# A change to a kernel

A Trainium2 kernel in Tile. Each change is traced through the code before it is run; then its result is given, and at the end why.

## The inputs

From the reference program:

~~~python
D_MODEL = 2048
BATCH = 1
SEQ = 256
DEPTH = 1
GRID_W = 64
D_MIX = D_MODEL
NH_A = 4
DH_A = D_MIX // 2 // NH_A
W_A = NH_A * DH_A
NH_B = 8
DH_B = (D_MIX - W_A) // NH_B
W_B = NH_B * DH_B
CHUNK = 64
WIN_ROWS_MAX = 8
WIN_COLS = 16
D_FF = ((8 * D_MODEL // 3 + 255) // 256) * 256
CONV_W = 3
N_MOD = 6
N_GATES = 4 * NH_A
IN_SIZES = (W_A, W_A, W_A, W_A, N_GATES, W_B, W_B, W_B)
IN_COLS = sum(IN_SIZES)
IN_SPLITS = tuple(int(s) for s in np.cumsum(IN_SIZES)[:-1])
EPS = 1e-6
DEPTH_2 = 2
N_MIXERS = 2
N_A = (DEPTH_2 + N_MIXERS - 1) // N_MIXERS
N_B = DEPTH_2 // N_MIXERS
NORM_EPS = 1e-6
SGU_BLOCK = 128
SGU_WIDTH = 2 * D_MODEL
SGU_GROUPS = 16
SGU_GROUP_DIM = SGU_WIDTH // SGU_GROUPS
MLA_HEADS = 16
Q_LORA_RANK = 448
KV_LORA_RANK = 512
QK_NOPE_DIM = 128
QK_ROPE_DIM = 64
V_HEAD_DIM = 128
MLA_WIDTH = MLA_HEADS * V_HEAD_DIM
ROPE_THETA = 10000.0
Q_BLOCK = 128
_drawn_inputs = setup_inputs
def setup_inputs(seed=0):
    out = dict(first_inputs(seed))
    for name, value in second_inputs(seed + 1).items():
        if name != "x":
            out[name + "_2"] = value
    return out
def setup_inputs(seed=0):
    import zlib
    import numpy as np
    out = dict(_drawn_inputs(seed))
    spreads = {}
    factors = {'g_norm1': 8.0,
     'g_head_a': 8.0,
     'rpb': 8.0,
     'g_norm2': 8.0,
     'conv_b': 8.0,
     'ada_b_2': 3.246,
     'post_g_2': 2.752,
     'sgu_norm_g_2': 6.012,
     'sgu_b_s_2': 5.077,
     'mla_q_norm_g_2': 8.0,
     'mla_kv_norm_g_2': 3.817}
    for name, (base, spread) in spreads.items():
        noise = np.random.default_rng([zlib.crc32(name.encode()), seed]).standard_normal(out[name].shape)
        drawn = base * np.exp(spread * noise) if base else spread * noise
        out[name] = __import__('jax').numpy.asarray(drawn.astype(out[name].dtype))
    for name, factor in factors.items():
        out[name] = (out[name] * factor).astype(out[name].dtype)
    return out
~~~

## The kernel

This version passes the check below. Parts that the changes do not touch are left out, as marked.

~~~python
from contextlib import ExitStack
import numpy as np
import concourse.bass as bass
import concourse.tile as tile
from concourse import mybir
from concourse._compat import with_exitstack
F32 = mybir.dt.float32
F32R = mybir.dt.float32r
AF = mybir.ActivationFunctionType
ALU = mybir.AluOpType
AX = mybir.AxisListType
PSUM = bass.MemoryType.PSUM
P = 128
S = 256
NB = 2
D = 2048
KD = D // P
DFF = 5632
KF = DFF // P
NCOL = 1024
KSUB = 2
UNITS = ((0, 1), (1, 1)) + tuple((k, 2) for k in range(2, 16, 2))
CHUNKS = ((0, 1), (1, 1), (2, 2), (4, 2), (6, 4), (10, 6))
LOOK = 2
DIRECT = 10
PIN = True
FILL = 0.0
DELAY = 1
ZB = 4
ZFROM = 0
ZSTEPS = 1
EPS = 1e-6
EXP_SET = "natural_log_exp_and_others"
C_ID, C_UP, C_LO, C_WIN, C_COS, C_SIN, C_REV, C_ALL = 0, 128, 256, 384, 448, 512, 576, 704
class Pinned:
    def __init__(self, tc, engine, state):
        self.tc, self.engine, self.state = tc, engine, state
    def __getattr__(self, name):
        f = getattr(self.engine, name)
        def call(*args, **kw):
            traced = self.tc.nc.cur_bb.bb.instructions
            n = len(traced)
            r = f(*args, **kw)
            if self.state["on"]:
                last = self.state["last"]
                for i in traced[n:]:
                    key = str(i.engine)
                    if key in last:
                        self.tc.add_manual_dep(i, last[key], ORDER, reason="order")
                    last[key] = i.name
            return r
        return call
ORDER = mybir.DependencyInfo(mybir.DependencyClass.NoSync, mybir.DependencyReason.DATA)
def constants():
    c = np.zeros((P, C_ALL), np.float32)
    r = np.arange(P)
    c[:, C_ID:C_ID + P] = np.eye(P)
    c[:, C_UP:C_UP + P] = r[:, None] <= r[None, :]
    c[:, C_LO:C_LO + P] = r[:, None] >= r[None, :]
    col = np.arange(64)
    first = np.clip(col - 8, 0, 48)[::-1]
    inside = (col[None, :] >= first[:, None]) & (col[None, :] < first[:, None] + 16)
    c[:, C_REV:C_REV + P] = np.kron(np.eye(2), np.eye(64)[::-1])
    c[:, C_WIN:C_WIN + 64] = np.tile(np.where(inside, 0.0, 1e30), (2, 1))
    inv = np.float32(10000.0) ** (-np.arange(0, 64, 2, dtype=np.float32) / np.float32(64))
    ang = (np.arange(S, dtype=np.float32)[:, None] * inv[None, :]).astype(np.float32)
    for b in range(NB):
        c[:, C_COS + 32 * b:C_COS + 32 * b + 32] = np.cos(ang[b * P:(b + 1) * P])
        c[:, C_SIN + 32 * b:C_SIN + 32 * b + 32] = np.sin(ang[b * P:(b + 1) * P])
    return c
@with_exitstack
def net(ctx: ExitStack, tc: tile.TileContext, I, out: bass.AP, until=None):
    nc = tc.nc
    pin = {"on": False, "last": {}}
    V, A, T, SY = (Pinned(tc, e, pin) for e in (nc.vector, nc.scalar, nc.tensor, nc.sync))
    G = nc.gpsimd
    def pinned(on):
        pin["on"] = on
        pin["last"].clear()
    def pool(name, bufs=1, stack=ctx, **kw):
        return stack.enter_context(tc.tile_pool(name=name, bufs=bufs, **kw))
    keep = pool("keep")
    wp = pool("wp")
    sm = pool("sm")
    ps = pool("ps", space=PSUM)
    def mm_bank():
        return ps.tile([P, 512], F32, tag="mm", name="mm", bufs=4)
    def at_bank():
        return ps.tile([P, 512], F32, tag="at", name="at", bufs=2)
    def ms_bank():
        return ps.tile([P, 512], F32, tag="ms", name="ms", bufs=2)
    def small(n, tag, bufs=4):
        return sm.tile([P, n], F32, tag=tag, name=tag, bufs=bufs)
    st_pool = [None]
    def stage8():
        return st_pool[0].tile([P, NB, NCOL], F32, tag="b8", name="b8", bufs=1)
    def stage4():
        return st_pool[0].tile([P, NB, 512], F32, tag="b4", name="b4", bufs=2)
    def scratch_hT():
        return keep.tile([P, 4, D], F32, tag="hT", name="scr")
    def w512(tag="w512", bufs=4):
        return sm.tile([P, 512], F32, tag=tag, name=tag, bufs=bufs)
    s1 = ctx.enter_context(ExitStack())
    s1m = pool("s1m", stack=s1)
    f8 = st_pool[0] = pool("f8", stack=s1)
    def slot(tag, shape, name, dt=F32):
        return f8.tile(shape, dt, tag=tag, name=name, bufs=1)
    A.preload_act_table_set(EXP_SET)
    cst = keep.tile([P, C_ALL], F32, name="cst")
    vecT = keep.tile([P, 352 + 32], F32, name="vecT")
    x = keep.tile([P, NB, D], F32, name="x")
    ones = keep.tile([P, P], F32, name="ones")
    mhalf = keep.tile([P, 8], F32, name="mhalf")
    adaT = keep.tile([P, 12, KD], F32, name="adaT")
    biasT = keep.tile([P, 12, KD], F32, name="biasT")
    cond = keep.tile([P, 2 * KD], F32, name="cond")
    mods = keep.tile([P, 5, KD], F32, name="mods")
    ident = cst[:, C_ID:C_ID + P]
    flip = cst[:, C_REV:C_REV + P]
    ones_r = keep.tile([P, P], F32R, name="ones_r")
    V.memset(ones, 1.0)
    V.tensor_copy(ones_r, ones)
    V.memset(mhalf, -0.5)
    rows = slot("f0", [P, 16, P], "rows")
    brows = rows[0:96, 4:6]
    G.memset(rows[:, 0:4], 0.0)
    SY.dma_start(out=rows[0:16, 3, :], in_=I["c"].rearrange("o (k p) -> (o k) p", p=P))
    SY.dma_start(out=rows[16:32, 3, :], in_=I["c_2"].rearrange("o (k p) -> (o k) p", p=P))
    SY.dma_start(out=cst, in_=I["cst"])
    def fm(name, row0, blk, n, width=P, src=None):
        src = I[name] if src is None else src
        SY.dma_start(out=rows[row0:row0 + n, blk, 0:width], in_=src)
    flat = lambda n, p=P: I[n].rearrange("o (k p) -> (o k) p", p=p)
    def load_first():
        SY.dma_start(out=brows[:, 0, :], in_=flat("b_ada"))
        fm("g_norm1", 0, 0, 16, src=flat("g_norm1"))
        fm("g_norm2", 16, 0, 16, src=flat("g_norm2"))
        fm("pre_g_2", 32, 0, 32, src=flat("pre_g_2"))
        fm("g_head_a", 64, 0, 8, src=flat("g_head_a"))
    def load_second():
        SY.dma_start(out=brows[:, 1, :], in_=flat("ada_b_2"))
        cw = I["conv_w"][0].rearrange("j (k p) -> (j k) p", p=P)
        fm("cw", 0, 1, 128, src=cw[0:128])
        fm("cw", 0, 2, 4, src=cw[128:132])
        fm("cb", 4, 2, 44, src=flat("conv_b"))
    def load_third():
        fm("pg", 48, 2, 32, src=flat("post_g_2"))
        fm("ng", 80, 2, 16, src=I["sgu_b_s_2"][0])
        fm("kv", 96, 2, 4, src=flat("mla_kv_norm_g_2"))
        fm("qn", 100, 2, 4, width=112, src=flat("mla_q_norm_g_2", 112))
    def transpose_first():
        pt = ms_bank()
        T.transpose(pt[:, 0:96], brows[:, 0, :], ident[0:96, 0:96])
        T.transpose(pt[:, 96:168], rows[0:72, 0, :], ident[0:72, 0:72])
        V.tensor_copy(biasT[:, 0:6, :].rearrange("p s k -> p (s k)"), pt[:, 0:96])
        V.tensor_copy(vecT[:, 0:72], pt[:, 96:168])
    def transpose_rest():
        pt = ms_bank()
        T.transpose(pt[:, 0:96], brows[:, 1, :], ident[0:96, 0:96])
        T.transpose(pt[:, 96:224], rows[:, 1, :], ident)
        T.transpose(pt[:, 224:328], rows[0:104, 2, :], ident[0:104, 0:104])
        V.tensor_copy(biasT[:, 6:12, :].rearrange("p s k -> p (s k)"), pt[:, 0:96])
        V.tensor_copy(vecT[:, 112:344], pt[:, 96:328])
    def vec(r0, n, blk=0):
        base = (0, 112, 240)[blk] + r0
        return vecT[:, base:base + n]
    pc = ms_bank()
    T.transpose(pc[:, 0:32], rows[0:32, 3, :], ident[0:32, 0:32])
    cT = small(32, "s32")
    V.tensor_copy(cT, pc[:, 0:32])
    e32 = small(32, "s32")
    A.activation(e32, cT, AF.Exp, scale=-1.0)
    V.tensor_scalar(out=e32, in0=e32, scalar1=1.0, scalar2=None, op0=ALU.add)
    V.reciprocal(e32, e32)
    V.tensor_mul(cond, cT, e32)
    def raw_tile():
        return wp.tile([P, KSUB * NCOL], F32, tag="raw", name="raw", bufs=4)
    ada_sets = [("w_ada", 0, j, 0) for j in range(6)] + [("ada_w_2", l, j, 16) for l in range(2) for j in range(3)]
    def ada_products(sets, c0, width, new_raw):
        wn, l, j, k0 = ada_sets[sets[0]]
        ns = len(sets)
        acc = wp.tile([P, NCOL], F32, tag="acc", name="acc", bufs=2)[:, 0:ns * width]
        kpp = KSUB * NCOL // (ns * width)
        src = I[wn][l, :, j * D:(j + ns) * D].rearrange("(k p) (s n) -> p k s n", p=P, s=ns)[:, :, :, c0:c0 + width]
        for kp in range(KD // kpp):
            raw = new_raw()
            for s in range(ns):
                SY.dma_start(out=raw.rearrange("p (k s n) -> p k s n", k=kpp, s=ns)[:, :, s],
                             in_=src[:, kp * kpp:(kp + 1) * kpp, s])
            for k in range(kpp):
                kb = kp * kpp + k
                cs = cond[:, k0 + kb:k0 + kb + 1]
                rk = raw[:, k * ns * width:(k + 1) * ns * width]
                if kb == 0:
                    V.tensor_scalar(out=acc, in0=rk, scalar1=cs, scalar2=None, op0=ALU.mult)
                else:
                    V.scalar_tensor_tensor(out=acc, in0=rk, scalar=cs, in1=acc, op0=ALU.mult, op1=ALU.add)
                if kb < KD - 1:
                    yield "load" if k == kpp - 1 else "product"
        return acc
    def ada_fold(acc):
        pf = ms_bank()
        nb = acc.shape[1] // P
        for b in range(nb):
            T.matmul(pf[:, b:b + 1], lhsT=acc[:, b * P:(b + 1) * P], rhs=ones[:, 0:1], start=True, stop=True)
        return pf[:, 0:nb]
    def ada_store(pf, sets, c0):
        ns, s0 = len(sets), sets[0]
        nb = pf.shape[1] // ns
        cs = slice(c0 // P, c0 // P + nb)
        V.tensor_tensor(out=adaT[:, s0:s0 + ns, cs], in0=pf.rearrange("p (s n) -> p s n", s=ns),
                        in1=biasT[:, s0:s0 + ns, cs], op=ALU.add)
    def ada_unit(si, c0):
        steps = ada_products([si], c0, NCOL, raw_tile)
        while True:
            try:
                if next(steps) == "load":
                    yield
            except StopIteration as done:
                ada_store(ada_fold(done.value), [si], c0)
                yield
                return
    def ada_gen():
        for si in range(2, len(ada_sets)):
            for half in range(2):
                yield from ada_unit(si, half * NCOL)
    ada = ada_gen()
    ada_state = {"done": 0, "credit": 0.0}
    def ada_step():
        try:
            next(ada)
            ada_state["done"] += 1
        except StopIteration:
            pass
    def ada_until(nsets):
        while ada_state["done"] < (nsets - 2) * 16:
            ada_step()
    def stage(total, rate, first=5.0, last=7.0):
        ada_state.update(rate=rate, at=0.0, first=first, last=total - last, credit=0.0)
    def tick(amount):
        ada_state["at"] += amount
        if ada_state["first"] <= ada_state["at"] <= ada_state["last"]:
            ada_state["credit"] += amount * ada_state["rate"]
            while ada_state["credit"] >= 1.0:
                ada_state["credit"] -= 1.0
                ada_step()
    def per_load(nn):
        return 4 if nn <= 512 else 2
    def load_piece(W, ks, i, m, n0, nn):
        r0, pr = ks[i]
        raw = raw_tile()[0:pr, 0:m * nn]
        SY.dma_start(out=raw.rearrange("p (k n) -> p k n", k=m),
                     in_=W[r0:r0 + m * pr, n0:n0 + nn].rearrange("(k p) n -> p k n", p=pr))
        return raw
    def split(src):
        pr, n = src.shape
        hi = wp.tile([P, NCOL], F32R, tag="hi", name="hi", bufs=3)[0:pr, 0:n]
        lo = wp.tile([P, NCOL], F32R, tag="lo", name="lo", bufs=3)[0:pr, 0:n]
        A.copy(hi, src)
        V.tensor_tensor(out=lo, in0=src, in1=hi.bitcast(F32), op=ALU.subtract)
        return hi, lo
    def products(hi, lo, kb0, acts, nn, nb, banks, first, last):
        pr = hi.shape[0]
        for b in range(NB):
            bs = slice(b * P, (b + 1) * P)
            for k, (xh, xl) in enumerate(acts):
                for w, a, st, sp in ((hi, xh, kb0 + k == first, False), (lo, xh, False, False),
                                     (hi, xl, False, kb0 + k == last)):
                    for c in range(nn // nb):
                        T.matmul(banks[b][c][:, 0:nb], lhsT=a[0:pr, bs], rhs=w[:, k * nn + c * nb:k * nn + (c + 1) * nb],
                                 start=st, stop=sp)
    def products_direct(w, kb0, acts, nn, nb, banks, first, last):
        pr = w.shape[0]
        for b in range(NB):
            for k, a in enumerate(acts):
                for c in range(nn // nb):
                    T.matmul(banks[b][c][:, 0:nb], lhsT=a[0:pr, b * P:(b + 1) * P],
                             rhs=w[:, k * nn + c * nb:k * nn + (c + 1) * nb], start=kb0 + k == first, stop=kb0 + k == last)
    def piece(W, ks, i, m, n0, nn, nb, banks, lhs, gi, first, last):
        raw = load_piece(W, ks, i, m, n0, nn)
        u = max(1, per_load(nn) // KSUB)
        for k0 in range(0, m, u):
            ku = min(u, m - k0)
            hi, lo = split(raw[:, k0 * nn:(k0 + ku) * nn])
            acts = [lhs(i + k0 + k, gi) for k in range(ku)]
            products(hi, lo, i + k0, acts, nn, nb, banks, first, last)
        tick(m * nn / (KSUB * NCOL))
    def new_banks(nn, nb):
        return [[mm_bank() for _ in range(nn // nb)] for _ in range(NB)]
    def side_banks():
        return [[at_bank()] for _ in range(NB)]
    def stream_steps(W, ks, groups, lhs, evac):
        for gi, (n0, nn, nb) in enumerate(groups):
            banks = new_banks(nn, nb)
            per = per_load(nn)
            for i in range(0, len(ks), per):
                piece(W, ks, i, min(per, len(ks) - i), n0, nn, nb, banks, lhs, gi, 0, len(ks) - 1)
                if i + per < len(ks):
                    yield
            evac(gi, n0, banks)
            yield
    def stream(*args):
        for _ in stream_steps(*args):
            pass
    def kblocks(rows_, p=P):
        return [(i * p, p) for i in range(rows_ // p)]
    def cgroups(c0, n, width=512, nb=512):
        return [(c0 + i * width, width, nb) for i in range(n // width)]
    def split_lhs(spool, srcT, order=None, pair=None):
        have = {}
        def get(i, gi):
            if i % 2 == 0:
                kb = order[i] if order else i
                if pair is None:
                    h = spool.tile([P, 2, S], F32R, tag="sh", name="sh", bufs=3)
                    l = spool.tile([P, 2, S], F32R, tag="sl", name="sl", bufs=3)
# ... lines 317 to 325 left out
    def row_bc(cols, dst):
        n = cols.shape[1]
        ch = sm.tile([P, 2, n], F32R, tag="ch", name="ch", bufs=2)
        V.tensor_copy(ch[:, 0], cols)
        V.tensor_tensor(out=ch[:, 1], in0=cols, in1=ch[:, 0].bitcast(F32), op=ALU.subtract)
        for c in range(0, n, 4):
            pt = ms_bank()
            for part in range(2):
                dg = sm.tile([P, 512], F32R, tag="w512", name="dg", bufs=4)
# ... lines 335 to 339 left out
    def row_load(src, n0, n, dst):
        SY.dma_start(out=dst, in_=bass.AP(tensor=src.tensor, offset=n0, ap=[[0, P], [1, n]]))
    def rsqrt_mean(dst, sums, n, width):
        V.tensor_scalar(out=dst, in0=sums, scalar1=1.0 / n, scalar2=EPS, op0=ALU.mult, op1=ALU.add)
        G.tensor_tensor(out=dst, in0=dst, in1=mhalf[:, 0:width], op=ALU.pow)
    def ssq_acc(src, acc):
        j = w512("junk", 1)
        A.activation(j[:, 0:src.shape[-1]], src, AF.Square, accum_out=acc)
    def fold(parts):
        s = small(2, "s2")
        V.tensor_reduce(out=s, in_=parts, axis=AX.X, op=ALU.add)
        return s
    def to_hT(r, a, b, hh, hl, chunks=tuple((4 * c, 4) for c in range(4))):
        for k0, kn in chunks:
            xs = sm.tile([P, NB, 512], F32, tag="xs", name="xs", bufs=2)
# ... lines 355 to 372 left out
    def new_hT():
        h = keep.tile([P, 2, KD, S], F32R, tag="hT", name="hT")
        return h[:, 0], h[:, 1]
    def scale_plus_one(dst, sc, g):
        V.scalar_tensor_tensor(out=dst, in0=sc, scalar=1.0, in1=g, op0=ALU.add, op1=ALU.mult)
    def evac_tm(banks, dst, nb=512, scale=None):
        for t in range(NB):
            for c, bk in enumerate(banks[t]):
                d = dst[:, t, c * nb:(c + 1) * nb]
                if scale is not None:
                    A.mul(d, bk[:, 0:nb], scale)
                elif c % 2:
                    V.tensor_copy(d, bk[:, 0:nb])
                else:
                    A.copy(d, bk[:, 0:nb])
    def transpose_pair(src, col, width=P, perm=None):
        pt = ms_bank()
        for k in range(2):
            for t in range(NB):
                T.transpose(pt[0:width, k * S + t * P:][:, :P], src[:, t, col + k * width:][:, :width], perm or ident)
        return pt
    def finish(t):
        with ExitStack():
            for b in range(NB):
                SY.dma_start(out=out[0, b * P:(b + 1) * P, :], in_=t[:, b, :])
    raws = [0]
    def head_raw():
        raws[0] += 1
        return slot(f"h{raws[0] % 3}", [P, KSUB * NCOL], "hraw")
# ... lines 402 to 404 left out
    def load_x():
        for t in range(NB):
            SY.dma_start(out=x[:, t, :], in_=I["x"][0, t * P:(t + 1) * P, :])
        load_first()
        transpose_first()
        parts = small(8, "ssq")
        for t in range(NB):
            for c in range(4):
                ssq_acc(x[:, t, c * 512:(c + 1) * 512], parts[:, t * 4 + c:t * 4 + c + 1])
        rsqrt_mean(r1, fold(parts.rearrange("p (t c) -> p t c", t=NB)), D, 2)
    def unit_cost(ui):
        return 16 * (0.1 + UNITS[ui][1] * 0.27)
    accs = {}
    def unit_products(ui):
        k0, kn = UNITS[ui]
        accs[ui] = yield from ada_products([0, 1], k0 * P, kn * P, head_raw)
    def unit_scaled(ui):
        k0, kn = UNITS[ui]
        xs = sm.tile([P, NB, 256], F32, tag="xs", name="xs", bufs=2)
        for t in range(NB):
            V.tensor_scalar(out=xs[:, t, 0:kn * P], in0=x[:, t, k0 * P:(k0 + kn) * P], scalar1=r1[:, t:t + 1],
                            scalar2=None, op0=ALU.mult)
        return xs
    def unit_folds(ui, xs):
        k0, kn = UNITS[ui]
        pf = ada_fold(accs.pop(ui))
        pt = ms_bank()
        for k in range(kn):
            for t in range(NB):
                T.transpose(pt[:, k * S + t * P:][:, :P], xs[:, t, k * P:(k + 1) * P], ident)
        return pf, pt
    def unit_modulates(ui, pf, pt):
        k0, kn = UNITS[ui]
        qs = slice(k0, k0 + kn)
        ada_store(pf, [0, 1], k0 * P)
        scale_plus_one(mods[:, 0, qs], adaT[:, 1, qs], vec(0, 16)[:, qs])
        h3 = hf[:, k0 % 8:k0 % 8 + kn, :] if k0 < DIRECT else w512().rearrange("p (k s) -> p k s", k=2)[:, 0:kn]
        for k in range(kn):
            A.activation(h3[:, k, :], pt[:, k * S:(k + 1) * S], AF.Identity,
                         scale=mods[:, 0, k0 + k:k0 + k + 1], bias=adaT[:, 0, k0 + k:k0 + k + 1])
        A.copy(hh[:, qs, :], h3)
        return h3
    def unit_ends(ui, h3):
        k0, kn = UNITS[ui]
        V.tensor_tensor(out=hl[:, k0:k0 + kn, :], in0=h3, in1=hh[:, k0:k0 + kn, :].bitcast(F32), op=ALU.subtract)
    W = I["w_in"][0]
    env = {}
    SLOTS = {"vb": "f0", "va": "f0", "qaT": "f1", "kaT": "h0", "catA": "h0", "catB": "h1", "kbT": "h2", "hA": "h2",
             "qbT": "h3"}
    def fm_tile(name):
        if name not in env:
            env[name] = slot(SLOTS[name], [P, 8, S], name)
        return env[name]
    def tm_tile(name):
        return slot(SLOTS[name], [P, NB, NCOL], name)
    def lhs_h(i, gi):
        return hh[:, i, :], hl[:, i, :]
    def to_fm(st, name, first, n, scale=None, perm=None):
        dstT = fm_tile(name)
        for k in range(0, n, 2):
            pt = transpose_pair(st, k * P, perm=perm)
            dst = dstT[:, first + k:first + k + 2, :].rearrange("p k s -> p (k s)")
            if scale is not None:
                A.mul(dst, pt, scale)
            else:
                (A.copy if k % 4 else V.tensor_copy)(dst, pt)
    def evac_fm(name, first=0):
        def go(gi, n0, banks):
            st = stage4()
            evac_tm(banks, st)
            to_fm(st, name, first + 4 * gi, 4)
        return go
    QS_B = -P ** -0.5
    pinned(PIN)
    first = unit_products(0)
    next(first)
    load_x()
    for _ in first:
        pass
    unit_ends(0, unit_modulates(0, *unit_folds(0, unit_scaled(0))))
    load_second()
    load_third()
    kb_s = [stage4(), stage4()]
    qk_s = slot("f1", [P, 2, NB, 512], "qk")
    qb_s, ka_s = qk_s[:, 0], qk_s[:, 1]
    vb_s = []
    def vb_tile():
        if not vb_s:
            vb_s.append(tm_tile("vb"))
        return vb_s[0]
    def kb_done():
        for c in range(2):
            to_fm(kb_s[c], "kbT", 4 * c, 4)
    sets = {"A": [(5136, NCOL, lambda c: kb_s[c], kb_done),
                  (4624, 512, lambda c: qb_s, lambda: to_fm(qb_s, "qbT", 4, 4, QS_B, flip))],
            "B": [(6160, NCOL, lambda c: vb_tile()[:, :, c * 512:(c + 1) * 512], lambda: None),
                  (1024, 512, lambda c: ka_s, lambda: to_fm(ka_s, "kaT", 0, 4))]}
    slots = []
    for ci, (k0, kn) in enumerate(CHUNKS):
        for turn, s_ in enumerate("BA" if ci % 2 else "AB"):
            opens = turn == 1 or ci == 0
            closes = turn == 0 or ci == len(CHUNKS) - 1
            for g, (n0, nn, dst, done) in enumerate(sets[s_]):
                per, u = per_load(nn), per_load(nn) // KSUB
                for i in range(k0, k0 + kn, per):
                    m = min(per, k0 + kn - i)
                    for kk in range(0, m, u):
                        ku = min(u, m - kk)
                        slots.append(dict(g=(s_, g), n0=n0, nn=nn, dst=dst, done=done, i=i, m=m, kk=kk, ku=ku,
                                          first=k0 if opens else -1, last=k0 + kn - 1 if closes else -1,
                                          opens=opens and i + kk == k0, closes=closes and i + kk + ku == k0 + kn,
                                          final=ci == len(CHUNKS) - 1, cost=ku * nn / NCOL))
    raw_of, hl_of, banks_of, parked = {}, {}, {}, set()
    def convert(j):
        if j < len(slots):
            s = slots[j]
            if s["kk"] == 0:
                raw_of[s["g"]] = load_piece(W, kblocks(D), s["i"], s["m"], s["n0"], s["nn"])
            src = raw_of[s["g"]][:, s["kk"] * s["nn"]:(s["kk"] + s["ku"]) * s["nn"]]
            hl_of[j] = src if s["i"] < DIRECT else split(src)
    def park(s):
        for t in range(NB):
            for c, bk in enumerate(banks_of[s["g"]][t]):
                d = s["dst"](c)[:, t, :]
                if s["g"] in parked:
                    V.tensor_tensor(out=d, in0=d, in1=bk, op=ALU.add)
                else:
                    A.copy(d, bk)
        parked.add(s["g"])
        if s["final"]:
            s["done"]()
    due = [min(j for j, s in enumerate(slots) if s["i"] + s["kk"] + s["ku"] > k0) - 3 for k0, _ in UNITS]
    started, current, tails, scaled, spent = 1, None, [], {}, 0.0
    for j in range(LOOK):
        convert(j)
    for j, s in enumerate(slots):
        def finish_tails():
            for tail in tails:
                ui, stage_, v = tail
                if stage_ == 1:
                    tail[1:] = [2, unit_modulates(ui, *v)]
                elif stage_ == 2:
                    unit_ends(ui, v)
                    tail[1:] = [3, None]
                    if ui == 1:
                        transpose_rest()
        pace = 0.0
        for u in range(1, len(UNITS)):
            todo = sum(unit_cost(q) for q in range(1, u + 1)) - spent
            room = sum(q["cost"] for q in slots[j:max(due[u], j) + 1])
            pace = max(pace, todo / room)
        direct = s["i"] < DIRECT
        busy_ = (0.0 if direct else 1.2 * s["cost"]) + (2.5 * s["cost"] if j and slots[j - 1]["closes"] else 0) + 0.6 * len(tails)
        budget = max(pace * s["cost"], FILL * (s["cost"] * (5.8 if direct else 4.4) - busy_)) - 0.05
        ended = []
        todo_ = [lambda: convert(j + LOOK), finish_tails]
        while budget > 0 and (started < len(UNITS) or current):
            if current is None:
                current = (started, unit_products(started))
                scaled[started] = unit_scaled(started)
                started += 1
            ui, steps = current
            if next(steps, "end") == "end":
                ended.append(ui)
                current = None
            if todo_:
                todo_.pop(0)()
            budget -= unit_cost(ui) / 16
            spent += unit_cost(ui) / 16
        for f in todo_:
            f()
        tails = [t for t in tails if t[1] < 3]
        if s["opens"]:
            banks_of[s["g"]] = side_banks() if s["g"][1] else new_banks(s["nn"], 512)
        kb = s["i"] + s["kk"]
        ends = (s["nn"], 512, banks_of[s["g"]], s["first"], s["last"])
        w = hl_of.pop(j)
        if s["i"] < DIRECT:
            products_direct(w, kb, [hf[:, (kb + k) % 8, :] for k in range(s["ku"])], *ends)
        else:
            products(*w, kb, [lhs_h(kb + k, 0) for k in range(s["ku"])], *ends)
        for ui in ended:
            tails.append([ui, -DELAY, None])
        for tail in tails:
            if tail[1] == 0:
                tail[1:] = [1, unit_folds(tail[0], scaled.pop(tail[0]))]
            elif tail[1] < 0:
                tail[1] += 1
        if s["closes"]:
            if s["final"] and s["g"][0] == "B":
                pinned(False)
            park(s)
    vb = vb_tile()
    stage(48, 1.07, 1.0, 2.0)
    rpb = I["rpb"]
    kbT, qbT, catB = env["kbT"], env["qbT"], fm_tile("catB")
    def neighbours(h):
        bt = s1m.tile([P, 6, 64], F32, tag="w256", name="bt", bufs=3)
        for half in range(2):
            SY.dma_start(out=bt[half * 64:half * 64 + 64],
                         in_=bass.AP(tensor=rpb.tensor, offset=(h * 15 + 5 - half) * 31 - 48,
                                     ap=[[1, 64], [31, 6], [1, 64]]))
        V.tensor_tensor(out=bt, in0=cst[:, C_WIN:C_WIN + 64].unsqueeze(1).to_broadcast([P, 6, 64]), in1=bt,
                        op=ALU.subtract)
        sc = at_bank()
        for b in range(NB):
            T.matmul(sc[:, b * S:(b + 1) * S], lhsT=qbT[:, h, b * P:(b + 1) * P], rhs=kbT[:, h, :], start=True, stop=True)
        sb = w512()
        mx = small(2, "mx")
        sr = small(2, "sr")
        for b in range(NB):
            bs = slice(b * S, (b + 1) * S)
            V.tensor_tensor_reduce(out=sb[:, bs], in0=sc[:, bs],
                                   in1=bt[:, 2 - 2 * b:6 - 2 * b, :].rearrange("p a c -> p (a c)"),
                                   scale=1.0, scalar=3e38, op0=ALU.add, op1=ALU.min, accum_out=mx[:, b:b + 1])
            A.activation(sb[:, bs], sb[:, bs], AF.Exp, scale=-1.0, bias=mx[:, b:b + 1], accum_out=sr[:, b:b + 1])
        V.reciprocal(sr, sr)
        pp = at_bank()
        for b in range(NB):
            bs = slice(b * S, (b + 1) * S)
            V.tensor_scalar(out=sb[:, bs], in0=sb[:, bs], scalar1=sr[:, b:b + 1], scalar2=None, op0=ALU.mult)
            for s in range(NB):
                T.transpose(pp[:, s * S + b * P:][:, :P], sb[:, b * S + s * P:][:, :P], flip)
        pT = w512()
        A.copy(pT, pp)
        po = at_bank()
        for s in range(NB):
            T.matmul(po[:, 0:S], lhsT=vb[:, s, h * P:(h + 1) * P], rhs=pT[:, s * S:(s + 1) * S],
                     start=s == 0, stop=s == 1)
        V.tensor_copy(catB[:, h, :], po[:, 0:S])
    for h in range(4, 8):
        neighbours(h)
    bg = keep.tile([P, 16], F32, name="bg")
    gt = keep.tile([P, NB, 4, 4], F32, name="gt")
    SY.dma_start(out=bg, in_=bass.AP(tensor=I["b_gates"].tensor, offset=0, ap=[[0, P], [1, 16]]))
    def evac_gates(gi, n0, banks):
        if gi == 0:
            for t in range(NB):
                V.tensor_tensor(out=gt[:, t].rearrange("p a b -> p (a b)"), in0=banks[t][0][:, 0:16], in1=bg, op=ALU.add)
            env["qb0"] = stage4()
        st = env["qb0"]
        for t in range(NB):
            if gi == 0:
                A.copy(st[:, t, 0:248], banks[t][0][:, 16:264])
            else:
                V.tensor_copy(st[:, t, 248:512], banks[t][0][:, 0:264])
        if gi == 1:
            to_fm(st, "qbT", 0, 4, QS_B, flip)
    stream(W, kblocks(D), cgroups(4096, 528, 264, 264), lhs_h, evac_gates)
    def gate_prep():
        f = gt[:, :, 1::2, :]
        li = gt[:, :, 0::2, :]
        sh = lambda t: t.rearrange("p (t d h) -> p t d h", t=NB, d=2)
        lf = keep.tile([P, 16], F32, name="lf")
        bc = keep.tile([P, 16], F32, name="bc")
        gs = keep.tile([P, 16], F32, name="gs")
        em = keep.tile([P, 16], F32, name="em")
        a = small(16, "s16")
        V.scalar_tensor_tensor(out=sh(a), in0=f, scalar=-1.0, in1=f, op0=ALU.mult, op1=ALU.max)
        A.activation(a, a, AF.Exp, scale=-1.0)
        A.activation(a, a, AF.Ln, bias=1.0)
        V.scalar_tensor_tensor(out=sh(lf), in0=f, scalar=0.0, in1=sh(a), op0=ALU.min, op1=ALU.subtract)
        up, lo = cst[:, C_UP:C_UP + P], cst[:, C_LO:C_LO + P]
        pb = ms_bank()
        col = lambda t, d: slice((t * 2 + d) * 4, (t * 2 + d) * 4 + 4)
        T.matmul(pb[:, col(0, 0)], lhsT=up, rhs=lf[:, col(0, 0)], start=True, stop=True)
        T.matmul(pb[:, col(1, 0)], lhsT=ones, rhs=lf[:, col(0, 0)], start=True, stop=False)
        T.matmul(pb[:, col(1, 0)], lhsT=up, rhs=lf[:, col(1, 0)], start=False, stop=True)
        T.matmul(pb[:, col(1, 1)], lhsT=lo, rhs=lf[:, col(1, 1)], start=True, stop=True)
        T.matmul(pb[:, col(0, 1)], lhsT=ones, rhs=lf[:, col(1, 1)], start=True, stop=False)
        T.matmul(pb[:, col(0, 1)], lhsT=lo, rhs=lf[:, col(0, 1)], start=False, stop=True)
        V.tensor_copy(bc, pb[:, 0:16])
        V.tensor_tensor(out=sh(gs), in0=li, in1=sh(bc), op=ALU.subtract)
        pr = ms_bank()
        for d in range(2):
            for t in range(NB):
                T.transpose(pr[0:4, d * S + t * P:][:, :P], gs[:, col(t, d)], ident)
        ncm = s1m.tile([4, 2, S], F32, name="ncm")
        pt = ms_bank()
        for d in range(2):
            cur = sm.tile([4, 2 * S], F32, tag="w512", name="scan", bufs=4)
            G.memset(cur, -3e38)
            off = P + (0 if d else 0)
            V.tensor_copy(cur[:, off:off + S], pr[0:4, d * S:(d + 1) * S])
            k = 1
            while k < S:
                nxt = sm.tile([4, 2 * S], F32, tag="w512", name="scan", bufs=4)
                G.memset(nxt, -3e38)
                src = off - k if d == 0 else off + k
                V.tensor_tensor(out=nxt[:, off:off + S], in0=cur[:, off:off + S], in1=cur[:, src:src + S], op=ALU.max)
                cur = nxt
                k *= 2
            for t in range(NB):
                T.transpose(pt[:, col(t, d)], cur[:, off + t * P:off + (t + 1) * P], ident[0:4, 0:4])
            V.tensor_scalar(out=ncm[:, d, :], in0=cur[:, off:off + S], scalar1=-1.0, scalar2=None, op0=ALU.mult)
        V.tensor_tensor(out=em, in0=bc, in1=pt[:, 0:16], op=ALU.add)
        A.activation(em, em, AF.Exp, scale=-1.0)
        return gs, ncm, em
    gs, ncm, em = gate_prep()
    for h in range(4):
        neighbours(h)
    stream(W, kblocks(D), [(1536, 512, 512)], lhs_h, evac_fm("kaT", 4))
    stream(W, kblocks(D), cgroups(0, NCOL), lhs_h, evac_fm("qaT"))
    kaT, qaT = env["kaT"], env["qaT"]
    va = tm_tile("va")
    stream(W, kblocks(D), cgroups(2048, NCOL), lhs_h,
           lambda gi, n0, bk: evac_tm(bk, va[:, :, gi * 512:(gi + 1) * 512]))
    hA = tm_tile("hA")
    hs = keep.tile([P, 4, NB], F32, name="hs")
    rh = keep.tile([P, 4, NB], F32, name="rh")
    for h in range(4):
        nbc = at_bank()
        for d in range(2):
            T.matmul(nbc[:, d * S:(d + 1) * S], lhsT=ident[0:4, h:h + 1].to_broadcast([4, P]), rhs=ncm[:, d, :], start=True, stop=True)
        sT = at_bank()
        for s in range(NB):
            for k in range(2):
                T.matmul(sT[:, s * S:(s + 1) * S], lhsT=kaT[:, 2 * h + k, s * P:(s + 1) * P], rhs=qaT[:, 2 * h + k, :],
                         start=k == 0, stop=k == 1)
        pm = {}
        for d in range(2):
            for s in range(NB):
                full = d == s
                t0, tn = (0, S) if full else (s * P, P)
                e = s1m.tile([P, 384], F32, tag="w256", name="e", bufs=3)
                gcol = (s * 2 + d) * 4 + h
                V.tensor_scalar(out=e[:, 0:tn], in0=nbc[:, d * S + t0:d * S + t0 + tn], scalar1=gs[:, gcol:gcol + 1],
                                scalar2=0.0, op0=ALU.add, op1=ALU.min)
                A.activation(e[:, 0:tn], e[:, 0:tn], AF.Exp)
                dg = e[:, s * P - t0:s * P - t0 + P]
                sign = 1 if d == 0 else -1
                G.affine_select(out=dg, in_=dg, pattern=[[sign, P]], compare_op=ALU.is_ge, fill=0.0, base=0,
                                channel_multiplier=-sign)
                p_ = s1m.tile([P, S], F32, tag="pm", name="pm", bufs=4)
                V.scalar_tensor_tensor(out=p_[:, 0:tn], in0=sT[:, s * S + t0:s * S + t0 + tn], scalar=1.0 / 16.0,
                                       in1=e[:, 0:tn], op0=ALU.mult, op1=ALU.mult)
                for t in range(NB):
                    if t0 <= t * P < t0 + tn:
                        pm[d, s, t] = p_[:, t * P - t0:t * P - t0 + P]
        num = sm.tile([P, NB, 2, 256], F32, tag="xs", name="num", bufs=2)
        den = small(4, "den").rearrange("p (t d) -> p t d", t=NB)
        pd = ms_bank()
        for t in range(NB):
            for d in range(2):
                src = [s for s in range(NB) if (d, s, t) in pm]
                for i, s in enumerate(src):
                    T.matmul(pd[:, 2 * t + d:2 * t + d + 1], lhsT=pm[d, s, t], rhs=ones[:, 0:1], start=i == 0,
                             stop=i == len(src) - 1)
        V.tensor_copy(den.rearrange("p t d -> p (t d)"), pd[:, 0:4])
        for t in range(NB):
            pn = ms_bank()
            for d in range(2):
                src = [s for s in range(NB) if (d, s, t) in pm]
                for i, s in enumerate(src):
                    T.matmul(pn[:, d * 256:(d + 1) * 256], lhsT=pm[d, s, t], rhs=va[:, s, h * 256:(h + 1) * 256],
                             start=i == 0, stop=i == len(src) - 1)
            A.copy(num[:, t].rearrange("p d e -> p (d e)"), pn)
        q = sm.tile([P, NB, 2], F32, tag="q4", name="q4", bufs=2)
        V.scalar_tensor_tensor(out=q, in0=den, scalar=-1.0, in1=den, op0=ALU.mult, op1=ALU.max)
        V.tensor_tensor(out=q, in0=q, in1=em.rearrange("p (t d h) -> p t d h", t=NB, d=2)[:, :, :, h], op=ALU.max)
        V.reciprocal(q, q)
        for t in range(NB):
            ht = hA[:, t, h * 256:(h + 1) * 256]
            V.tensor_scalar(out=ht, in0=num[:, t, 0, :], scalar1=q[:, t, 0:1], scalar2=None, op0=ALU.mult)
            V.scalar_tensor_tensor(out=ht, in0=num[:, t, 1, :], scalar=q[:, t, 1:2], in1=ht, op0=ALU.mult,
                                   op1=ALU.add)
            ssq_acc(ht, hs[:, h, t:t + 1])
        rsqrt_mean(rh[:, h], hs[:, h], 256, 2)
    def evac_oa(gi, n0, banks):
        st = stage4()
        catA = fm_tile("catA")
        for t in range(NB):
            o = w512()
            A.activation(o, banks[t][0], AF.Sigmoid)
            for h2 in range(2):
                h = 2 * gi + h2
                V.scalar_tensor_tensor(out=st[:, t, h2 * 256:(h2 + 1) * 256], in0=hA[:, t, h * 256:(h + 1) * 256],
                                       scalar=rh[:, h, t:t + 1], in1=o[:, h2 * 256:(h2 + 1) * 256],
                                       op0=ALU.mult, op1=ALU.mult)
        for k in range(0, 4, 2):
            pt = transpose_pair(st, k * P)
            for j in range(2):
                kb = 4 * gi + k + j
                A.mul(catA[:, kb, :], pt[:, j * S:(j + 1) * S], vec(64 + kb, 1))
    stream(W, kblocks(D), cgroups(3072, NCOL), lhs_h, evac_oa)
    catA = env["catA"]
    if until == "cat":
        for b, cx in enumerate((catA, catB)):
            SY.dma_start(out=out[0, b * P:(b + 1) * P, :], in_=cx.rearrange("p k s -> p (k s)"))
        return
    def residual(gate, sums, sums2=None, g2=None):
        def go(gi, n0, banks):
            for t in range(NB):
                for c, bk in enumerate(banks[t]):
                    n = n0 + c * 512
                    xc = x[:, t, n:n + 512]
                    tmp = w512()
                    V.tensor_tensor(out=tmp, in0=bk, in1=gate[:, n:n + 512], op=ALU.mult)
                    V.tensor_tensor(out=xc, in0=xc, in1=tmp, op=ALU.add)
                    i = t * 4 + n // 512
                    ssq_acc(xc, sums[:, i:i + 1])
                    if g2 is not None:
                        V.tensor_tensor(out=xc, in0=xc, in1=g2[:, n:n + 512], op=ALU.mult)
                        ssq_acc(xc, sums2[:, i:i + 1])
        return go
    def flat8(t):
        return t.rearrange("p t n -> p (t n)")
    def reordered(W_, order):
        return [(kb * P, P) for kb in order]
    order = list(range(8, 16)) + list(range(8))
    parts = small(8, "ssq")
    def cat_pair(kb):
        return (catA if kb < 8 else catB)[:, kb % 8:kb % 8 + 2, :]
    def pair_slot(j):
        t = slot(("f0", "f1", "h3")[j % 3], [P, 2, 4, S], "pair", F32R)
        return t[:, 0, 0:2], t[:, 1, 0:2]
    get = split_lhs(None, cat_pair, order, pair_slot)
    gate = scratch_hT()[:, 0]
    W = I["w_out"][0]
    def gates_ready(gi, n0, banks):
        if gi == 0:
            ada_until(3)
            row_bc(adaT[:, 2], gate)
        residual(gate, parts)(gi, n0, banks)
    stream(W, reordered(W, order), cgroups(0, D), get, gates_ready)
    s1.close()
    if until == "x1":
        return finish(x)
    ada_until(5)
    stage(132, 0.42)
    r2 = small(2, "s2")
    rsqrt_mean(r2, fold(parts.rearrange("p (t c) -> p t c", t=NB)), D, 2)
# ... lines 837 to 841 left out
    glu = glu_p.tile([P, KF, S], F32, name="glu")
# ... lines 843 to 863 left out
    def evac_u(gi, n0, banks):
        nch = len(banks[0])
        st = stage4()
        evac_tm(banks, st)
        for k in range(0, 4 * nch, 2):
            fb = n0 // P + k
            pt = transpose_pair(st, k * P)
            gl = glu[:, fb:fb + 2, :].rearrange("p k s -> p (k s)")
            V.tensor_tensor(out=gl, in0=gl, in1=pt, op=ALU.mult)
    W = I["w_up"][0]
# ... lines 874 to 890 left out
        def evac_down(gi, n0, banks):
            if gi == 0:
                ada_until(6)
                row_bc(adaT[:, 5], gate)
            residual(gate, parts, parts2, gfin)(gi, n0, banks)
# ... lines 896 to 905 left out
    rf = keep.tile([P, 2], F32, name="rf")
# ... lines 907 to 916 left out
    SW = 4096
    s1 = ctx.enter_context(ExitStack())
    sg = pool("sg", stack=s1)
    v = sg.tile([P, NB, SW], F32, name="v")
    wsT = sg.tile([P, 16, P], F32, name="wsT")
    stats = sg.tile([P, NB, 8, 6], F32, name="stats")
    s2 = s1.enter_context(ExitStack())
    st_pool[0] = pool("st3", stack=s2)
    def spatial_weights():
        ws = stage8().rearrange("p t n -> p (t n)").rearrange("p (g s) -> p g s", g=16)
        SY.dma_start(out=ws, in_=I["sgu_w_s_2"][0].rearrange("g t s -> t g s"))
        G.memset(ws[0:64, :, 64:128], 0.0)
        for g in range(0, 16, 4):
            pt = ms_bank()
            for j in range(4):
                T.transpose(pt[:, j * P:(j + 1) * P], ws[:, g + j, :], ident)
            A.copy(wsT[:, g:g + 4, :].rearrange("p g t -> p (g t)"), pt)
    def evac_v(gi, n0, banks):
        for t in range(NB):
            n = n0 - SW
            A.activation(v[:, t, n:n + 512], banks[t][0], AF.Gelu)
            V.bn_stats(out=stats[:, t, n // 512, :], in_=v[:, t, n:n + 512])
        if gi == 0:
            spatial_weights()
    W = I["sgu_w_in_2"][0]
# ... lines 942 to 967 left out
    def evac_mul(func, c0):
        def go(gi, n0, banks):
            for t in range(NB):
                for c, bk in enumerate(banks[t]):
                    n = n0 - c0 + c * 512
                    o = w512()
                    A.activation(o, bk, func)
                    V.tensor_tensor(out=v[:, t, n:n + 512], in0=v[:, t, n:n + 512], in1=o, op=ALU.mult)
        return go
# ... lines 977 to 979 left out
    yT = keep.tile([P, 32, S], F32, tag="hT", name="yT")
# ... lines 981 to 989 left out
        def go(gi, n0, banks):
            if gi == 0:
                ada_until(nsets)
                gm = small(16, "gm", 2)
                V.tensor_tensor(out=gm, in0=gsrc, in1=psrc, op=ALU.mult)
                row_bc(gm, gp)
            for t in range(NB):
                for c, bk in enumerate(banks[t]):
                    n = n0 + c * 512
                    ssq_acc(bk, sums[:, t * 4 + n // 512:t * 4 + n // 512 + 1])
                    V.tensor_tensor(out=yb[:, t, n:n + 512], in0=bk, in1=gp[:, n:n + 512], op=ALU.mult)
        def end(sums_x):
            ry = small(2, "s2")
            rsqrt_mean(ry, fold(sums.rearrange("p (t c) -> p t c", t=NB)), D, 2)
            for t in range(NB):
                for c in range(4):
                    xc = x[:, t, c * 512:(c + 1) * 512]
                    V.scalar_tensor_tensor(out=xc, in0=yb[:, t, c * 512:(c + 1) * 512], scalar=ry[:, t:t + 1], in1=xc,
                                           op0=ALU.mult, op1=ALU.add)
                    if sums_x is not None:
                        ssq_acc(xc, sums_x[:, t * 4 + c:t * 4 + c + 1])
                    else:
                        SY.dma_start(out=out[0, t * P:(t + 1) * P, c * 512:(c + 1) * 512], in_=xc)
# ... lines 1013 to 1036 left out
    oT = ml.tile([P, 16, S], F32, name="oT")
    krT = ml.tile([P, 2, S], F32, name="krT")
    mk = ml.tile([P, S], F32, name="mk")
    cos = cst[:, C_COS:C_COS + 64].rearrange("p (b i) -> p b i", b=NB)
    sin = cst[:, C_SIN:C_SIN + 64].rearrange("p (b i) -> p b i", b=NB)
    def rope(dst, src):
        n = src.shape[2]
        cb = cos.unsqueeze(2).to_broadcast([P, NB, n, 32])
        sb = sin.unsqueeze(2).to_broadcast([P, NB, n, 32])
        a, b = src[:, :, :, 0:32], src[:, :, :, 32:64]
        for half, (f0, f1, op) in enumerate(((cb, sb, ALU.subtract), (sb, cb, ALU.add))):
            tmp = ml.tile([P, NB, 4, 32], F32, tag="rope", name="rope", bufs=2)
            tn, d = tmp[:, :, 0:n, :], dst[:, :, :, half * 32:(half + 1) * 32]
            V.tensor_tensor(out=d, in0=a, in1=f0, op=ALU.mult)
            V.tensor_tensor(out=tn, in0=b, in1=f1, op=ALU.mult)
            V.tensor_tensor(out=d, in0=d, in1=tn, op=op)
    cqhl = ml.tile([P, 2, 4, S], F32R, name="cqhl")
    ckhl = ml.tile([P, 2, 4, S], F32R, name="ckhl")
    def evac_lat(gi, n0, banks):
# ... lines 1056 to 1058 left out
        if gi == 0:
            env["lat"] = lat.tile([P, NB, NCOL], F32, name="lat")
# ... lines 1061 to 1072 left out
        kr2 = ml.tile([P, NB, P], F32, tag="kr2", name="kr2", bufs=1)
# ... lines 1074 to 1094 left out
    def evac_z(gi, n0, banks):
        st = stage4()
        for t in range(NB):
            A.activation(st[:, t, :], banks[t][0], AF.Silu)
        for k in range(0, 4, 2):
            pt = transpose_pair(st, k * P)
            kb = (n0 - 1024) // P + k
            o2 = oT[:, kb:kb + 2, :].rearrange("p k s -> p (k s)")
            if kb < ZB:
                (A.copy if k % 4 else V.tensor_copy)(o2, pt)
            else:
                V.tensor_tensor(out=o2, in0=o2, in1=pt, op=ALU.mult)
# ... lines 1107 to 1110 left out
    heads = pool("heads", stack=s2)
    stream(W_in, kblocks(D), cgroups(1024, ZB * P), lhs_h, evac_z)
    def lhs_of(hl_):
        return lambda i, gi: (hl_[:, 0, i, :], hl_[:, 1, i, :])
    QS = float(192 ** -0.5)
    A.preload_act_table_set(EXP_SET)
    def projections(hg):
        qT = heads.tile([P, 2, S], F32, tag="qT", name="qT", bufs=2)
        kT = heads.tile([P, 2, S], F32, tag="kT", name="kT", bufs=2)
        vv = heads.tile([P, NB, 2, P], F32, tag="vv", name="vv", bufs=2)
        qrT = heads.tile([P, S], F32, tag="qrT", name="qrT", bufs=2)
        def evac_q(gi, n0, banks):
# ... lines 1123 to 1126 left out
            qr = ml.tile([P, NB, 2, 64], F32, tag="qr", name="qr", bufs=2)
# ... lines 1128 to 1137 left out
        def evac_kv(gi, n0, banks):
            st = sm.tile([P, NB, 2, P], F32, tag="xs", name="kst", bufs=2)
            for t in range(NB):
                b4 = banks[t][0].rearrange("p (h e d) -> p h e d", h=2, e=2)
                A.copy(st[:, t], b4[:, :, 0, :])
                V.tensor_copy(vv[:, t], b4[:, :, 1, :])
            pt = ms_bank()
            for k in range(2):
                for t in range(NB):
                    T.transpose(pt[:, k * S + t * P:][:, :P], st[:, t, k, :], ident)
            A.copy(kT.rearrange("p k s -> p (k s)"), pt)
# ... lines 1149 to 1172 left out
    def turned(e):
        pp = at_bank()
        for i in range(3):
            T.transpose(pp[:, i * P:(i + 1) * P], e[:, i * P:(i + 1) * P], ident)
        pT = w512()
        A.copy(pT[:, 0:3 * P], pp[:, 0:3 * P])
        return pT
    def values(h, vv, pT):
        po = ms_bank()
        T.matmul(po[:, 0:S], lhsT=vv[:, 0, h % 2, :], rhs=pT[:, 0:S], start=True, stop=False)
        T.matmul(po[:, P:S], lhsT=vv[:, 1, h % 2, :], rhs=pT[:, S:3 * P], start=False, stop=True)
        if h < ZB:
            V.tensor_tensor(out=oT[:, h, :], in0=oT[:, h, :], in1=po[:, 0:S], op=ALU.mult)
        else:
            A.copy(oT[:, h, :], po[:, 0:S])
    z_steps = stream_steps(W_in, kblocks(D), cgroups(1024 + ZB * P, (KD - ZB) * P), lhs_h, evac_z)
    ready = None
    for hg in range(9):
# ... lines 1191 to 1197 left out
        after = next(steps)
        if ready:
            for j in range(2):
                values(2 * hg - 2 + j, vv, pTs[j])
            if hg > ZFROM:
                for _ in range(ZSTEPS):
                    next(z_steps, None)
        ready = after
    for _ in z_steps:
# ... lines 1207 to 1221 left out
_INS = ["x", "c", "w_ada", "b_ada", "g_norm1", "w_in", "b_gates", "g_head_a", "rpb", "w_out", "g_norm2", "w_up",
# ... lines 1223 to 1225 left out
def kernel(**inputs):
# ... lines 1227 to 1230 left out
    for name in _INS + ["cst"]:
        a = constants() if name == "cst" else np.ascontiguousarray(inputs[name])
        arrays[f"in_{name}_dram"] = a
        args[name] = nc.dram_tensor(f"in_{name}_dram", a.shape, mybir.dt.from_np(a.dtype), kind="ExternalInput").ap()
    o = nc.dram_tensor("out_0_dram", (1, S, D), F32, kind="ExternalOutput").ap()
# ... lines 1236 to 1240 left out
~~~

## The check

Each version is built for the chip and then run in the instruction-level simulator with its race detector on. The run must end, and the outputs must be finite and agree with the reference within bounds. A version can fail by a data race, a semaphore race, a deadlock, NaN or inf, wrong values, a read of memory that it has not written, or a refusal by the build. The simulator fills memory that was never written with NaN and refuses most reads of bytes that still belong to an earlier tile. Tile gives a tile its slot at its first write; tiles of one tag take their slots in the order in which the code first writes them, while other ready work may be reordered; a deadlock over slots is found when the kernel is built.

## Change 1, to the kernel above

~~~diff
--- before.py
+++ after.py
@@ -27,7 +27,7 @@
 FILL = 0.0
 DELAY = 1
 ZB = 4
-ZFROM = 0
+ZFROM = 2
 ZSTEPS = 1
 EPS = 1e-6
 EXP_SET = "natural_log_exp_and_others"
@@ -633,6 +633,8 @@
                      start=s == 0, stop=s == 1)
         V.tensor_copy(catB[:, h, :], po[:, 0:S])
     for h in range(4, 8):
+        for _ in range(1):
+            ada_step()
         neighbours(h)
     bg = keep.tile([P, 16], F32, name="bg")
     gt = keep.tile([P, NB, 4, 4], F32, name="gt")
~~~

### Trace

1. The diff, hunk by hunk.
   - Hunk 1 sets `ZFROM` from 0 to 2. It moves the `next(z_steps, None)` calls in the `hg` loop, which touch `mm` and `ms` banks, `raw`/`hi`/`lo`, `b4`, and `oT` blocks 4 to 11.
   - Hunk 2 adds one `ada_step()` before each `neighbours(h)` for h = 4..7. Each touches `raw` (4 bufs), `acc` (2 bufs), `cond`, the SY queue and VectorE. It could reach an `ms` bank and `adaT`.

2. Z steps counted. `cgroups(1024 + ZB * P, (KD - ZB) * P)` is `cgroups(1536, 1536)`, so n0 = 1536, 2048, 2560. `per_load(512)` is 4, so each group has pieces at i = 0, 4, 8, 12. It yields after the first three, and after `evac`. That is 4 steps a group and 12 in all.
   - Before: one step at each of hg = 1..8, 4 left for the drain.
   - After: `hg > 2` gives one at each of hg = 3..8, which is 6, and 6 for the drain `for _ in z_steps`.
   - All 12 still run.

3. Does `evac_z` read `oT` before it is written? For n0 = 1536, kb is 4 and 6, both at least `ZB`, so `V.tensor_tensor(out=o2, in0=o2, in1=pt, ...)` needs heads 4..7. That evac is the fourth step, now at hg = 6. At hg = 6 `values(2 * hg - 2 + j, ...)` has just written heads 10 and 11, so 0..11 exist. Group 2048 needs heads 8..11 and evacuates on step 8, now in the drain. Group 2560 needs 12..15, also in the drain, after hg = 8 wrote 14 and 15. Old timing wrote heads 6 and 7 at hg = 4, exactly in time; the new one only adds slack.

4. Does a block get multiplied before the head's copy replaces it? For h at least 4, `A.copy(oT[:, h, :], po[:, 0:S])` comes first and the multiply later in code order for every block. Heads 0..3 use the gates from the earlier `stream(..., ZB * P ...)`, which is not moved.

5. PSUM slots for the moved group. `new_banks(512, 512)` takes 2 of 4 `mm` banks, opened at step 1. Formerly held over hg = 1..4 and 5..8, now over hg = 3..6 and from 7 into the drain. At most one z group is open, so 2 banks remain for others. The body of `projections` is partly left out, so its own count cannot be formed; the z side never holds more than 2 `mm` banks, as before. In the drain the groups follow one another and each evac frees its pair.

6. Are `hh`/`hl`, `b4` and the pools alive in the longer drain? The old drain already ran group 2560 whole at that place, with `lhs_h`, `stage4()` and `transpose_pair`. The two extra steps use the same objects and nothing from `heads`. Lines after the drain are partly left out but come after it.

7. One `ada_step()` traced. `ada_gen` begins at si = 2, `("w_ada", 0, 2, 0)`, width 1024, ns = 1, kpp = 2048/1024 = 2, so 8 loads. Step 1 allocates `acc`, loads raw 0, multiplies kb 0 and accumulates kb 1, then yields "load". Steps 2, 3 and 4 cover kb 2..3, 4..5, 6..7. The fold is step 8, so none of the four takes an `ms` bank.

8. Inputs ready? `cond` is written by `V.tensor_mul(cond, cT, e32)` near the top. `biasT[:, 0:6]` comes from `transpose_first`, needed only at the store. `stage(48, ...)` precedes the loop, and `ada_step` uses no rate.

9. Can slots deadlock? Each raw's last reader is before the "load" yield, so no raw stays held. `acc` keeps 1 of 2 slots until its fold; the head's `accs` were popped and folded by `unit_folds` already. The raw DMA may wait on SY for work of the last A slots, and the following `bt` DMA may wait behind it. That work needs no `bt`, so no cycle forms. `pinned(False)` was set at the final B close, so no manual edge joins in.

10. Does the count stay honest? `done` rises by 4 with 4 real yields. `ada_until(3)` wants 16, which is 2 units of 8 steps, and stays exact. Later folds move up to 4 steps earlier. They fall in `tick`, at a piece's end, where the printed evacs hold no `ms` bank. Exhaustion is caught by `except StopIteration`. Each `adaT` column range is stored once, in unchanged order, so values are the same.

11. Legality. The new VectorE ops take `rk` and `acc` in SBUF from partition 0, so the two-quadrant hang condition of the Trainium skill's "VectorE: DVE Perf Modes" is not met. No tile shape or tag grows.

12. Weighing. The riskiest access is the read of `oT` in `evac_z` at its new time, closed by the later position against `values(2 * hg - 2 + j, vv, pTs[j])`. The second is `acc` held across `neighbours`, closed by its two slots. What remains is the unseen part of `projections`. The forecast is a pass.

Verdict before the run: it passes the check (chance of passing: 95 in 100).

### Result

The version passed the check.

## Why change 1 passed

A near version read memory that it had not written, or went out of bounds:

~~~text
RuntimeError: Attempt to read data for sbuf tensor oT_15580 (id: 2584) accessed memory that's potentially conflicting with
  - v_10070 (line 920, id: 1675)
~~~

From that version to this one:

~~~diff
--- before.py
+++ after.py
@@ -27,6 +27,6 @@
 FILL = 0.0
 DELAY = 1
-ZB = 8
-ZFROM = 0
+ZB = 4
+ZFROM = 2
 ZSTEPS = 1
 EPS = 1e-6
@@ -634,4 +634,6 @@
         V.tensor_copy(catB[:, h, :], po[:, 0:S])
     for h in range(4, 8):
+        for _ in range(1):
+            ada_step()
         neighbours(h)
     bg = keep.tile([P, 16], F32, name="bg")
~~~

The place most easily broken is the multiply in `evac_z`, `V.tensor_tensor(out=o2, in0=o2, in1=pt, op=ALU.mult)`, which needs the heads already copied into `oT`. In the loop, `values(2 * hg - 2 + j, vv, pTs[j])` writes two heads, and only then is a z step taken. A group evacuates on its fourth step.

With `ZB = 4` and `ZFROM = 2`, steps begin at hg = 3. The first evacuation is at hg = 6, needs heads 4 to 7, and finds 0 to 11. The other two groups evacuate in the drain, after heads 14 and 15.

In the near version, `ZB = 8` makes the first interleaved group start at n0 = 2048, so it needs heads 8 to 11. `ZFROM = 0` puts its fourth step at hg = 4, where only heads up to 7 exist. Nothing earlier writes blocks 8 to 11, since the `kb < ZB` copies fill only 0 to 7. The message names exactly such a read: `oT_15580` on bytes that still belong to `v_10070`. The deciding rule, that most reads of bytes that still belong to an earlier tile are refused, comes from the check, and that this one is refused from the message; the head count comes from the code.

The added `ada_step()` calls only advance the same generator by four of the eight steps of one unit, and reach no fold.

The trace in hindsight. The forecast was right. Step 3 decided it, and its counts hold: evacuation on the fourth step, at hg = 6, with heads 0 to 11 written. Step 2's 12 steps (6 in the loop, 6 in the drain) and step 7's 8 steps a unit also recount correctly. Step 10's "They fall in `tick`" is not shown to be complete, because the printed `ada_until` also calls `ada_step`, including inside evacuations. Step 5 rested on the left-out body of `projections`; the pass settles that the build found no slot deadlock. It settles nothing about the chip.

To carry over. When a change moves an interleaved generator's start or the split between copied and multiplied blocks, find the trip on which each group evacuates and compare the blocks it multiplies with those written by then.
